# A change to a kernel

A Trainium2 kernel in Tile. Each change is traced through the code before it is run; then its result is given, and at the end why.

## The inputs

From the reference program:

~~~python
D_MODEL = 2048
BATCH = 1
SEQ = 256
DEPTH = 1
HEAD_DIM = 64
BLOCK_Q = 128
SWA_HEADS = 16
SWA_KV_HEADS = 2
SWA_WINDOW = 128
NSA_HEADS = 16
NSA_KV_HEADS = 2
CMP_BLOCK = 32
CMP_STRIDE = 16
CMP_HIDDEN = 256
SEL_BLOCK = 64
SEL_TOPK = 16
SEL_LOCAL = 2
NSA_WINDOW = 512
REL_BUCKETS = 32
REL_MAX_DIST = 4096
REL_HEADS = SWA_HEADS + NSA_HEADS
MEM_LEN = 256
XA_HEADS = 4
XA_HEAD_DIM = 128
D_FF = 4 * D_MODEL
DN_ALPHA = (2.0 * DEPTH) ** 0.25
DN_BETA = (8.0 * DEPTH) ** -0.25
LN_EPS = 1e-5
NEG_INF = -1e30
FORCE_SCORE = 1e4
SPLIT_SIZES = (SWA_HEADS * HEAD_DIM, SWA_KV_HEADS * HEAD_DIM, SWA_KV_HEADS * HEAD_DIM, NSA_HEADS * HEAD_DIM,
               NSA_KV_HEADS * HEAD_DIM, NSA_KV_HEADS * HEAD_DIM, NSA_KV_HEADS * HEAD_DIM,
               NSA_KV_HEADS * HEAD_DIM, NSA_KV_HEADS * HEAD_DIM, NSA_KV_HEADS * HEAD_DIM,
               3 * NSA_HEADS, 2 * D_MODEL)
kernel_name = "hybrid_swa_sink_nsa_gated_deepnorm"
~~~

The reference program's inputs, by name, type and shape:

~~~text
x: float32 [1, 256, 2048]
mem: float32 [1, 256, 2048]
w_in: float32 [1, 2048, 7216]
attn_sinks: float32 [1, 16]
rel_bias_table: float32 [32, 32]
cmp_pos_k: float32 [1, 32, 64]
cmp_w1_k: float32 [1, 2048, 256]
cmp_w2_k: float32 [1, 256, 64]
cmp_pos_v: float32 [1, 32, 64]
cmp_w1_v: float32 [1, 2048, 256]
cmp_w2_v: float32 [1, 256, 64]
w_branch_swa: float32 [1, 1024, 2048]
w_branch_nsa: float32 [1, 1024, 2048]
w_mix_out: float32 [1, 2048, 2048]
ln1_g: float32 [1, 2048]
ln1_b: float32 [1, 2048]
xa_w_q: float32 [1, 2048, 512]
xa_w_kv: float32 [1, 2048, 1024]
xa_w_o: float32 [1, 512, 2048]
ln2_g: float32 [1, 2048]
ln2_b: float32 [1, 2048]
mlp_w1: float32 [1, 2048, 8192]
mlp_w2: float32 [1, 8192, 2048]
ln3_g: float32 [1, 2048]
ln3_b: float32 [1, 2048]
~~~

## The kernel

This version passes the check below. Parts that the changes do not touch are left out, as marked.

~~~python
import math
from contextlib import ExitStack
import numpy as np
import concourse.bass as bass
import concourse.tile as tile
from concourse import mybir
from concourse._compat import with_exitstack
from concourse.masks import make_identity
F32 = mybir.dt.float32
F32R = mybir.dt.float32r
AF = mybir.ActivationFunctionType
OP = mybir.AluOpType
AX = mybir.AxisListType.X
PSUM = bass.MemoryType.PSUM
P = 128
S = 256
D = 2048
KD = D // P
NEG = -1e30
EPS = 1e-5
ALPHA = 2.0 ** 0.25
GELU_C = math.sqrt(2.0 / math.pi)
COL_QA, COL_KA, COL_VA, COL_QB = 0, 1024, 1152, 1280
COL_KC, COL_KS = 2304, 2560
COL_GA, COL_GB = 3120, 5168
RAW_BUFS = 5
AHEAD = 3
CHUNK = 1072
def fp(ap):
    return ap.bitcast(F32)
class Chunk:
    def __init__(self, loads, n, mm, pre=None, with_split=None, post=None, cap=AHEAD, extra=None):
        self.loads, self.n, self.mm = loads, n, mm
        self.pre, self.with_split, self.post, self.cap = pre, with_split, post, cap
        self.extra = extra
class Side:
    def __init__(self):
        self.jobs, self.active, self.locks = [], [], set()
    def add(self, gen, label):
        self.active.append([gen, label, next(gen)])
    def job(self, gen, label):
        self.jobs.append((gen, label))
    def phase(self, which):
        if which == "pe" and self.jobs:
            gen, label = self.jobs.pop(0)
            self.add(gen, label)
        for item in list(self.active):
            if item[2] == which:
                try:
                    item[2] = next(item[0])
                except StopIteration:
                    self.active.remove(item)
    def require(self, *labels):
        while any(i[1] in labels for i in self.active) or any(j[1] in labels for j in self.jobs):
            self.phase("ev")
            self.phase("pe")
    def take(self, name):
        while name in self.locks:
            yield "pe"
        self.locks.add(name)
    def give(self, name):
        self.locks.remove(name)
@with_exitstack
def layer(ctx: ExitStack, tc: tile.TileContext, x, mem, w_in, attn_sinks, rel_bias_table,
          cmp_pos_k, cmp_w1_k, cmp_w2_k, cmp_pos_v, cmp_w1_v, cmp_w2_v, w_branch_swa, w_branch_nsa,
          w_mix_out, ln1_g, ln1_b, xa_w_q, xa_w_kv, xa_w_o, ln2_g, ln2_b, mlp_w1, mlp_w2, ln3_g, ln3_b,
          onehot, umask, blockmask, out):
# ... lines 68 to 70 left out
    side = Side()
    box = {}
    const = ctx.enter_context(tc.tile_pool(name="const", bufs=1))
    stream = ctx.enter_context(tc.tile_pool(name="stream", bufs=1))
    big = ctx.enter_context(tc.tile_pool(name="big", bufs=1))
    psum = ctx.enter_context(tc.tile_pool(name="psum", bufs=1, space=PSUM))
    def slot(i, shape, dt, name):
        return big.tile(shape, dt, tag=f"T{i}", name=name)
    def bank(tag, name, shape=(P, 512), bufs=None):
        return psum.tile(list(shape), F32, tag=tag, name=name, bufs=bufs or (4 if tag == "acc" else 1))
    ident = const.tile([P, P], F32, name="ident")
    make_identity(nc, ident)
    rowmask = const.tile([P, 1], F32, name="rowmask")
    nc.vector.memset(rowmask, 1.0)
    nc.vector.memset(rowmask[0:31], 0.0)
    sinks = const.tile([P, 16], F32, name="sinks")
    mhalf = const.tile([P, 1], F32, name="mhalf")
    nc.vector.memset(mhalf, -0.5)
    stats = const.tile([P, 2, 4, 6], F32, name="stats")
    mv = const.tile([P, 2, 2], F32, name="mv")
    rstd = const.tile([P, 2, 2], F32, name="rstd")
    chunks = []
    def two(ap):
        return ap.rearrange("p (a b) -> p a b", a=2)
    state = {"load": 0, "split": 0}
    raws, hs, ls, consumed = {}, {}, {}, set()
    def emit_load():
        c = state["load"]
        raw = stream.tile([P, CHUNK], F32, tag="raw", name="raw", bufs=RAW_BUFS)
        for dst, src in chunks[c].loads:
            nc.sync.dma_start(out=dst(raw), in_=src)
        raws[c] = raw
        state["load"] += 1
    def emit_loads():
        while state["load"] < len(chunks) and (state["load"] < RAW_BUFS or state["load"] - RAW_BUFS in consumed):
            emit_load()
    def emit_splits(upto):
        while state["split"] <= min(upto, len(chunks) - 1):
# ... lines 109 to 112 left out
            else:
                h, l = (stream.tile([P, CHUNK], F32R, tag=t, name=t, bufs=AHEAD + 1) for t in "hl")
# ... lines 115 to 122 left out
    def run_chunks():
        for i, ch in enumerate(chunks):
            if ch.pre:
                ch.pre()
            emit_loads()
            side.phase("ev")
            emit_splits(i + min(ch.cap, 1 if i < 3 else 2 if i < 6 else AHEAD))
            emit_loads()
            ch.mm(hs[i], ls[i])
            if ch.post:
                ch.post()
            side.phase("pe")
    def row_src(w, k, n0, n):
        return w[k * P:(k + 1) * P, n0:n0 + n]
    def mm_x(acc, xh, xl, h, l, cols, first, last):
        if first or last:
            for (s, b), a in acc.items():
                c0, c1 = cols[b]
                nc.tensor.matmul(a, lhsT=xh(s), rhs=h[:, c0:c1], start=first, stop=False)
                nc.tensor.matmul(a, lhsT=xh(s), rhs=l[:, c0:c1], start=False, stop=False)
                nc.tensor.matmul(a, lhsT=xl(s), rhs=h[:, c0:c1], start=False, stop=last)
            return
        for s in range(2):
            for lhs, rhs in ((xh, h), (xh, l), (xl, h)):
                for b, (c0, c1) in enumerate(cols):
                    nc.tensor.matmul(acc[s, b], lhsT=lhs(s), rhs=rhs[:, c0:c1], start=False, stop=False)
    def mm_w(acc, xh, xl, h, l, first, last, opens=None, closes=None, cols=None):
        for t, a in enumerate(acc):
            c0 = cols[t] if cols else t * P
            c = slice(c0, c0 + P)
            nc.tensor.matmul(a, lhsT=h[:, c], rhs=xh, start=first and (t % 2 == 0 if opens is None else t in opens),
                             stop=False)
            nc.tensor.matmul(a, lhsT=h[:, c], rhs=xl, start=False, stop=False)
            nc.tensor.matmul(a, lhsT=l[:, c], rhs=xh, start=False,
                             stop=last and (t % 2 == 1 if closes is None else t in closes))
    def block_x(w, kt, n0, n, lhs, evac, tags=("acc",) * 4, pre=None, pres=None, with_split=None, rows_last=0, extra=()):
        nb = max(1, n // 512)
        bw = min(n, 512)
# ... lines 161 to 163 left out
        for k0 in range(0, kt, a_k):
            def mm(h, l, k0=k0):
                if k0 == 0:
                    tiles = [bank(tags[j], "acc") for j in range(2 * nb)]
                    box["acc"] = {(s, b): tiles[s * nb + b][:, :bw] for s in range(2) for b in range(nb)}
                if rows_last and k0 >= kt - rows_last:
                    held = box.setdefault("held", [])
                    held.append((k0, h, l))
                    if chunkwise and k0 < kt - 1:
                        for b in range(nb):
                            mm_rows(held[-1:], 0, b)
                    if k0 == kt - 1:
                        for s in range(2):
                            for b in range(nb):
                                mm_rows(held[-1:] if s == 0 and chunkwise else held, s, b)
                                evac({(s, b): box["acc"][s, b]})
                    return
                for a in range(a_k):
                    k = k0 + a
                    xh, xl = lhs(k)
                    mm_x(box["acc"], lambda s: xh[:, s * P:(s + 1) * P], lambda s: xl[:, s * P:(s + 1) * P],
                         h, l, [(a * n + b * bw, a * n + (b + 1) * bw) for b in range(nb)], k == 0, k == kt - 1)
            def mm_rows(held, s, b):
                a = box["acc"][s, b]
                for k, h, l in held:
                    xh, xl = (t[:, s * P:(s + 1) * P] for t in lhs(k))
                    h, l = (t[:, b * bw:(b + 1) * bw] for t in (h, l))
                    nc.tensor.matmul(a, lhsT=xh, rhs=h, start=k == 0, stop=False)
                    nc.tensor.matmul(a, lhsT=xh, rhs=l, start=False, stop=False)
                    nc.tensor.matmul(a, lhsT=xl, rhs=h, start=False, stop=k == kt - 1)
            def post():
                evac({(s, b): box["acc"][s, b] for s in range(2) for b in range(nb)})
            if a_k == 1:
# ... lines 197 to 200 left out
            chunks.append(Chunk(loads, 1024, mm, pre=pres[k0] if pres else pre if k0 == 0 else None,
# ... lines 202 to 204 left out
                                extra=extra[k0 - kt + rows_last] if 0 <= k0 - kt + rows_last < len(extra) else None))
    def block_w(w, n0, n, rhs, evac, tags=("acc",) * 4, pre=None):
        nt = n // P
        a_k = 1024 // n
        box = {}
        for k0 in range(0, KD, a_k):
            def mm(h, l, k0=k0):
                if k0 == 0:
                    tiles = [bank(tags[j], "acc") for j in range((nt + 1) // 2)]
                    box["t"] = tiles
                    box["acc"] = [tiles[t // 2][:, (t % 2) * S:(t % 2 + 1) * S] for t in range(nt)]
                for a in range(a_k):
                    k = k0 + a
                    xh, xl = rhs(k)
                    mm_w(box["acc"], xh, xl, h[:, a * n:(a + 1) * n], l[:, a * n:(a + 1) * n], k == 0, k == KD - 1)
            def post():
                evac(box["t"])
            if a_k == 1:
                loads = [(lambda r: r[:, :n], row_src(w, k0, n0, n))]
            else:
                loads = [(lambda r: r[:, :1024].rearrange("p (a n) -> p a n", a=a_k),
                          w[k0 * P:(k0 + a_k) * P, n0:n0 + n].rearrange("(a p) n -> p a n", p=P))]
            chunks.append(Chunk(loads, 1024, mm, pre=pre if k0 == 0 else None,
                                post=post if k0 + a_k == KD else None))
    flip = {"n": 0}
    def copy_any(out_, in_, scale=None):
        flip["n"] ^= 1
        if flip["n"]:
            if scale is None:
                nc.scalar.copy(out_, in_)
            else:
                nc.scalar.mul(out_, in_, scale)
        else:
            if scale is None:
                nc.vector.tensor_copy(out_, in_)
            else:
                nc.vector.tensor_scalar(out_, in_, scale, None, op0=OP.mult)
    def hilo(h_ap, l_ap, src, scale=None):
        if scale is None:
            nc.scalar.copy(h_ap, src)
            nc.vector.tensor_sub(l_ap, src, fp(h_ap))
        else:
            nc.scalar.mul(h_ap, src, scale)
            nc.vector.scalar_tensor_tensor(l_ap, src, scale, fp(h_ap), op0=OP.mult, op1=OP.subtract)
    def transpose_pairs(src, th, tl, pairs, tag):
        for m in pairs:
            if tag == "mi":
                yield from side.take(tag)
            ps = bank(tag, "tr")
            for k in range(2):
                for s in range(2):
                    c = (2 * m + k) * P
                    nc.tensor.transpose(ps[:, (2 * k + s) * P:(2 * k + s + 1) * P], src[:, s, c:c + P], ident)
            yield "ev"
            hilo(th[:, 2 * m:2 * m + 2, :], tl[:, 2 * m:2 * m + 2, :], ps.rearrange("p (k s) -> p k s", k=2))
            if tag == "mi":
                side.give(tag)
            yield "pe"
    pa_cm = tc.tile_pool(name="pa", bufs=1, reuse_waits="tile")
    pa = pa_cm.__enter__()
    xraw = slot(5, [P, 2, D], F32, "xraw")
    xth = slot(0, [P, KD, S], F32R, "xth")
    xtl = slot(1, [P, KD, S], F32R, "xtl")
    def load_x(c0, c1, eng=nc.sync):
        eng.dma_start(out=xraw[:, :, c0:c1], in_=x[:, c0:c1].rearrange("(s p) n -> p s n", p=P))
    load_x(0, 256)
    tab = pa.tile([32, 32], F32, name="tab")
    early = slot(3, [P, 3200], F32, "early")
    kraw = early[:, :768].rearrange("p (i s) -> p i s", i=3)
    oneh, umsk, usb = (early[:32, 768 + 384 * i:1152 + 384 * i] for i in range(3))
    posd = [early[:32, 1920 + P * i:2048 + P * i] for i in range(2)]
    post = pa.tile([P, 2, 32], F32, name="post")
    w2k = pa.tile([P, 2, P], F32, name="w2k")
    w2v = pa.tile([P, 2, 64], F32, name="w2v")
    bmask = pa.tile([64, 4], F32, name="bmask")
    udram = tc.dram_tile([32, 384], F32, name="udram")
    nc.gpsimd.dma_start(out=tab, in_=rel_bias_table)
    nc.gpsimd.dma_start(out=oneh, in_=onehot)
    nc.gpsimd.dma_start(out=umsk, in_=umask)
    nc.gpsimd.dma_start(out=sinks, in_=attn_sinks[0:1, :].to_broadcast([P, 16]))
    for c in range(512, D, 512):
        load_x(c, c + 512, nc.gpsimd)
    for i, pos in enumerate((cmp_pos_k, cmp_pos_v)):
        for j in range(2):
            nc.gpsimd.dma_start(out=posd[i][:, j * 64:(j + 1) * 64], in_=pos[0])
    for j in range(2):
        nc.gpsimd.dma_start(out=w2k[:, :, j * 64:(j + 1) * 64], in_=cmp_w2_k[0].rearrange("(k p) d -> p k d", p=P))
    nc.gpsimd.dma_start(out=w2v, in_=cmp_w2_v[0].rearrange("(k p) d -> p k d", p=P))
    nc.gpsimd.dma_start(out=bmask, in_=blockmask)
    tbias = {}
    def load_bias(u):
        t = pa.tile([P, 4, S], F32, tag="tbias", name="tbias", bufs=2)
        ud = udram
        nc.gpsimd.dma_start(out=t, in_=bass.AP(tensor=ud.tensor, offset=ud.offset + 4 * u * 384,
                                               ap=[[1, P], [384, 4], [1, S]]))
        tbias[u] = t
    def small_start():
        for _ in range(4):
            yield "pe"
        yield from side.take("mi")
        ps = bank("mi", "ups")
        nc.tensor.matmul(ps[:32, :384], lhsT=tab, rhs=oneh, start=True, stop=True)
        for i in range(2):
            nc.tensor.transpose(ps[:, 384 + 32 * i:416 + 32 * i], posd[i], ident[:32, :32])
        yield "ev"
        nc.vector.tensor_add(usb, ps[:32, :384], umsk)
        nc.vector.tensor_copy(post, ps[:, 384:448].rearrange("p (i j) -> p i j", i=2))
        side.give("mi")
        nc.gpsimd.dma_start(out=udram, in_=usb)
        yield "pe"
        yield "ev"
        load_bias(0)
        load_bias(1)
    hv = pa.tile([P, 2, 432], F32, name="hv")
    gt = pa.tile([P, 2, 48], F32, name="gt")
    kah = pa.tile([P, 2, S], F32R, name="kah")
    kal = pa.tile([P, 2, S], F32R, name="kal")
    ksh = pa.tile([P, 2, 512], F32R, name="ksh")
    ksl = pa.tile([P, 2, 512], F32R, name="ksl")
    blk = slot(4, [P, 2, KD, 32], F32, "blk")
    nc.gpsimd.memset(blk, 0.0)
    hid = {}
    kc = pa.tile([P, 2, 2, 16], F32R, name="kc")
    bd = pa.tile([64, 2, 4, 64], F32, name="bd")
    def xk(k):
        return xth[:, k, :], xtl[:, k, :]
    def kv_loads(k):
        rows = w_in[k * P:(k + 1) * P]
        def halves(ap):
            return ap.rearrange("p (a n) -> p a n", a=2)
        return [(lambda r: halves(r[:, :1024])[:, :, :P], halves(rows[:, COL_KA:COL_KA + 256])),
                (lambda r: r[:, 128:384], rows[:, COL_KC:COL_KC + 256]),
                (lambda r: halves(r[:, 384:896])[:, :, :P], halves(rows[:, COL_KS:COL_KS + 256])),
                (lambda r: r[:, 944:1072], rows[:, COL_KS + 256:COL_KS + 384]),
                (lambda r: r[:, 768:944], rows[:, COL_KS + 384:COL_KS + 560])]
    cbox = {}
    def stacks():
        for i, (kh, kl, c0) in enumerate(((kah, kal, 0), (ksh, ksl, 0), (ksh, ksl, S))):
            for g in range(2):
                src = kraw[64 * g:64 * g + 64, i, :]
                for half in (g, 1 - g):
                    o = slice(64 * half, 64 * half + 64)
                    nc.scalar.mul(kh[o, g, c0:c0 + S], src, 0.125)
                same = fp(kh[64 * g:64 * g + 64, g, c0:c0 + S])
                for half in (g, 1 - g):
                    o = slice(64 * half, 64 * half + 64)
                    nc.vector.scalar_tensor_tensor(kl[o, g, c0:c0 + S], src, 0.125, same, op0=OP.mult,
                                                   op1=OP.subtract)
                yield "ev"
        nc.scalar.activation(gt, hv[:, :, 384:432], AF.Tanh, scale=0.5)
        nc.vector.tensor_scalar(gt, gt, 1.0, None, op0=OP.add)
    def compress_blocks():
        cps = cbox["c"]
        for i in range(2):
            v = cps[:, i * S:(i + 1) * S].rearrange("p (c j t) -> p t j c", j=8, t=2)
            pv = post[:, i, :].rearrange("p (j t) -> p t j", t=2)
            for g in range(2):
                gr = slice(64 * g, 64 * g + 64)
                for t in range(2):
                    for hi in range(2):
                        nc.vector.tensor_add(
                            blk[64 * t:64 * t + 64, i, 8 * hi:8 * hi + 8, 16 * g:16 * g + 15],
                            v[gr, t, :, hi:hi + 15],
                            pv[gr, t, 8 * hi:8 * hi + 8].unsqueeze(2).to_broadcast([64, 8, 15]))
                yield "ev"
    def evac_c(acc):
        nc.vector.tensor_copy(hv[:, 0, :], acc["x0"])
        nc.scalar.copy(kraw[:, 0:2, :], two(acc["w0"]))
        nc.vector.tensor_copy(hv[:, 1, :], acc["x1"])
        nc.scalar.copy(kraw[:, 2, :], acc["w1"][:, :S])
        def first():
            yield "ev"
            yield from compress_blocks()
            side.add(compress(), "compress")
        def second():
            yield "ev"
            yield from stacks()
        side.add(first(), "cblk")
        side.add(second(), "stacks")
    def make_c():
        for k in range(KD):
            def mm(h, l, k=k):
                if k == 0:
                    cbox["acc"] = [bank("acc", "acc") for _ in range(4)]
                    cbox["c"] = bank("o", "acc")
                a = cbox["acc"]
                xh, xl = xk(k)
                first, last = k == 0, k == KD - 1
                mm_x({(0, 0): a[0][:, :432], (1, 0): a[1][:, :432]},
                     lambda s: xh[:, s * P:(s + 1) * P], lambda s: xl[:, s * P:(s + 1) * P], h, l, [(512, 944)],
                     first, last)
                outs = [a[2][:, :S], cbox["c"][:, :S], cbox["c"][:, S:], a[2][:, S:], a[3][:, :S]]
                mm_w(outs, xh, xl, h, l, first, last, (0, 1, 4), (2, 3, 4), (0, 128, 256, 384, 944))
            def post():
                a = cbox["acc"]
                evac_c({"x0": a[0][:, :432], "x1": a[1][:, :432], "w0": a[2], "w1": a[3]})
            chunks.append(Chunk(kv_loads(k), 1072, mm, post=post if k == KD - 1 else None))
    w1s = {}
    def load_cmp():
        for _ in range(6):
            yield "ev"
        for i, w1 in enumerate((cmp_w1_k, cmp_w1_v)):
            w1s[i] = slot((2, 5)[i], [P, KD, S], F32, f"w1s{i}")
            for k in range(0, KD, 4):
                nc.sync.dma_start(out=w1s[i][:, k:k + 4, :],
                                  in_=w1[0][k * P:(k + 4) * P, :].rearrange("(k p) n -> p k n", p=P))
                yield "ev"
    def compress():
        for _ in range(2):
            yield "pe"
        yield from side.take("mi")
        ps = bank("mi", "hid")
        for i in range(2):
            for k in range(KD):
                nc.tensor.matmul(ps[:32, i * S:(i + 1) * S], lhsT=blk[:, i, k, :], rhs=w1s[i][:, k, :],
                                 start=k == 0, stop=k == KD - 1)
                if k % 4 == 3:
                    yield "pe"
        hid["ps"] = ps
        yield from compress_rest()
    def compress_rest():
        yield "ev"
        side.give("mi")
        ps = hid["ps"]
        hx, hq = early[:32, 2176:2688], early[:32, 2688:3200]
        ht = pa.tile([P, 2, 32], F32, name="ht")
        hr = pa.tile([P, 2, 2, 4, 16], F32, name="hr")
        nc.scalar.copy(hx, ps[:32, :])
        nc.vector.tensor_mul(hq, hx, hx)
        nc.vector.tensor_scalar(hq, hq, 0.044715, 1.0, op0=OP.mult, op1=OP.add)
        nc.vector.tensor_mul(hq, hq, hx)
        yield "ev"
        nc.scalar.activation(hq, hq, AF.Tanh, scale=GELU_C)
        nc.vector.scalar_tensor_tensor(hx, hq, 1.0, hx, op0=OP.add, op1=OP.mult)
        yield "pe"
        yield from side.take("mi")
        ps = bank("mi", "hidt")
        for j in range(4):
            nc.tensor.transpose(ps[:, 32 * j:32 * j + 32], hx[:, j * P:(j + 1) * P], ident[:32, :32])
        yield "ev"
        side.give("mi")
        nc.vector.tensor_copy(ht, ps[:, :64].rearrange("p (t c) -> p t c", t=2))
        nc.vector.tensor_copy(hr.rearrange("p k g h c -> p (k g) h c"),
                              ps[:, 64:128].rearrange("p (a c) -> p a c", c=16).unsqueeze(2).to_broadcast([P, 4, 4, 16]))
        yield "pe"
        yield from side.take("mi")
        ps = bank("mi", "kvc")
        for t in range(2):
            nc.tensor.matmul(ps[:, :32], lhsT=w2k[:, t, :], rhs=ht[:, t, :], start=t == 0, stop=t == 1)
        for g in range(2):
            for t in range(2):
                nc.tensor.matmul(ps[:64, 64 + 64 * g:128 + 64 * g],
                                 lhsT=hr[:, t, g].rearrange("p h c -> p (h c)"), rhs=w2v[:, t, :],
                                 start=t == 0, stop=t == 1)
        yield "ev"
        side.give("mi")
        hilo(kc[:, :, 0, :], kc[:, :, 1, :], two(ps[:, :32]), 0.0625)
        for g in range(2):
            nc.vector.scalar_tensor_tensor(bd[:, g], ps[:64, 64 + 64 * g:128 + 64 * g].unsqueeze(1).to_broadcast([64, 4, 64]),
                                           0.5, bmask.unsqueeze(2).to_broadcast([64, 4, 64]), op0=OP.mult, op1=OP.mult)
    def evac_q(i, tiles):
        raw = slot(4 + i, [P, 8, S], F32, f"qraw{i}")
        for b, t in enumerate(tiles):
            copy_any(raw[:, 2 * b:2 * b + 2, :], two(t))
        return raw
    def stack_q(qs, raw):
        for b in range(4):
            yield "ev"
            for e in range(2):
                src = raw[64 * e:64 * e + 64, 2 * b:2 * b + 2, :]
                h_ap = qs[64 * e:64 * e + 64, 4 * b + e:4 * b + e + 3:2, :]
                l_ap = qs[64 * (1 - e):64 * (1 - e) + 64, 4 * b + e:4 * b + e + 3:2, :]
                nc.scalar.copy(h_ap, src)
                (nc.gpsimd if e else nc.vector).tensor_sub(l_ap, src, fp(h_ap))
    qs_a = qs_b = None
    yt = {}
    class Unit:
        pass
    def unit(u):
        n = Unit()
        n.u, n.nsa, n.g, n.h0 = u, u >= 4, (u % 4) // 2, 4 * (u % 4)
        n.qs = qs_b if n.nsa else qs_a
        return n
    def unit_tiles(n):
        for name in ("mx", "nm", "sm", "es"):
            setattr(n, name, pa.tile([P, 16], F32, tag=name, name=name, bufs=4))
    def y_tile(n):
        n.y = pa.tile([P, 2, S], F32, tag="y", name="y", bufs=2)
    def softmax_job(n, qk, regions, pv, sv, sink=None, begin=False, new_o=False, last=False, done=None):
        yield "pe"
        if begin:
            unit_tiles(n)
        lg = bank("lg", "lg")
        for c, w, s, h, rh, rl in qk:
            o = lg[:, c:c + w]
            if len(rh.shape) == 3:
                o = two(o)
            q = n.qs[:, n.h0 + h, s * P:(s + 1) * P]
            nc.tensor.matmul(o, lhsT=q, rhs=rh, start=True, stop=False)
            nc.tensor.matmul(o, lhsT=q, rhs=rl, start=False, stop=True)
        yield "ev"
        p = pa.tile([P, 512], F32, tag="p", name="p", bufs=4)
        for c, w, h, st in regions:
            nc.vector.tensor_tensor_reduce(p[:, c:c + w], lg[:, c:c + w], tbias[n.u][:, h, :w][:, ::-1], 1.0, -3e38,
                                           OP.add, OP.max, n.mx[:, st:st + 1])
        if last:
            if n.u + 2 < 8:
                load_bias(n.u + 2)
        mx, nm, es = sv(n.mx), sv(n.nm), sv(n.es)
        if not n.nsa:
            sk = sinks[:, n.h0 + sink[0]:n.h0 + sink[1]]
            nc.vector.tensor_max(mx, mx, sk)
        nc.vector.tensor_scalar(nm, mx, -1.0, None, op0=OP.mult)
        if not n.nsa:
            nc.vector.tensor_add(es, sk, nm)
# ... lines 520 to 525 left out
        yield "ev"
        yield "pe"
        pt = bank("pt", "pt")
        for i in range(4):
            nc.tensor.transpose(pt[:, i * P:(i + 1) * P], p[:, i * P:(i + 1) * P], ident)
        yield "ev"
        ptt = pa.tile([P, 512], F32, tag="ptt", name="ptt", bufs=3)
# ... lines 533 to 542 left out
        def g():
            yield from side.take("mi")
            ps = bank("mi", "ytr")
            for k in range(2):
                for s in range(2):
                    nc.tensor.transpose(ps[:, (2 * k + s) * P:(2 * k + s + 1) * P], n.y[:, s, k * P:(k + 1) * P], ident)
            yield "ev"
            k0 = 2 * (n.u % 4)
            th, tl = yt["b" if n.nsa else "a"]
            hilo(th[:, k0:k0 + 2, :], tl[:, k0:k0 + 2, :], ps.rearrange("p (k s) -> p k s", k=2), scale)
            side.give("mi")
        return g()
    def bcast(ap, a):
        return ap.unsqueeze(2).to_broadcast([P, a, 64])
# ... lines 557 to 560 left out
        def done():
            yield "ev"
            if "a" not in yt:
                t = slot(4, [P, 2, 8, S], F32R, "yat")
                yt["a"] = (t[:, 0], t[:, 1])
            y_tile(n)
            nc.vector.tensor_add(n.sm[:, 0:8], n.sm[:, 0:8], n.es[:, 0:8])
            nc.vector.reciprocal(n.sm[:, 0:8], n.sm[:, 0:8])
            nc.vector.tensor_mul(n.y.rearrange("p s (h d) -> p (s h) d", d=64), n.o.rearrange("p (a d) -> p a d", d=64),
                                 bcast(n.sm[:, 0:8], 8))
            yield "pe"
            yield from y_out(n, None)
# ... lines 573 to 583 left out
    def cmp_job(n):
# ... lines 585 to 587 left out
        lg = bank("lg", "lgc")
# ... lines 589 to 593 left out
        p = pa.tile([P, 2, 4, 16], F32, tag="pc", name="pc", bufs=2)
        nc.vector.memset(p, NEG)
        lv = lg[:, :S].rearrange("p (s h a c) -> p a s h c", s=2, h=4, a=2)
        t = tbias[n.u]
        for s, w in ((0, 7), (1, 15)):
# ... lines 599 to 602 left out
        cm = pa.tile([P, 3, 8], F32, tag="cm", name="cm", bufs=3)
        nc.vector.reduce_max(cm[:, 0], pv, axis=AX)
        nc.vector.tensor_sub(pv, pv, cm[:, 0].unsqueeze(2).to_broadcast([P, 8, 16]))
        yield "ev"
        pf = p.rearrange("p s h c -> p (s h c)")
# ... lines 608 to 610 left out
        nc.vector.tensor_mul(cm[:, 1].rearrange("p (s h) -> p s h", s=2), cm[:, 1].rearrange("p (s h) -> p s h", s=2),
                             gt.rearrange("p s (h j) -> p j s h", j=3)[:, 0, :, n.h0:n.h0 + 4])
        nc.vector.tensor_mul(cm[:, 1, 0:4], cm[:, 1, 0:4], rowmask.to_broadcast([P, 4]))
        yield "ev"
        yield "pe"
        pt = bank("pt", "ptc")
        for s in range(2):
            nc.tensor.transpose(pt[:64, s * P:(s + 1) * P], pf[:, 64 * s:64 * s + 64], ident)
        yield "ev"
        ptt = pa.tile([P, 512], F32, tag="ptt", name="pttc", bufs=3)
        nc.scalar.copy(ptt[:64, :S], pt[:64, :S])
        yield "ev"
        yield "pe"
        o = bank("o", "oc")
        for s in range(2):
            nc.tensor.matmul(o[:, s * S:(s + 1) * S], lhsT=ptt[:64, s * P:(s + 1) * P],
                             rhs=bd[:, g].rearrange("p h d -> p (h d)"), start=True, stop=True)
        yield "ev"
        y_tile(n)
        nc.vector.tensor_mul(n.y.rearrange("p s (h d) -> p (s h) d", d=64), o.rearrange("p (a d) -> p a d", d=64),
                             bcast(cm[:, 1], 8))
    def nsa_unit(u):
# ... lines 633 to 635 left out
        def gather(s):
            def done():
                yield "ev"
                sl = slice(8 * s, 8 * s + 8)
                sm = n.sm[:, sl]
                nc.vector.reciprocal(sm, sm)
                gv = gt[:, s].rearrange("p (h j) -> p j h", j=3)[:, 1:3, n.h0:n.h0 + 4]
                smv = sm.rearrange("p (b h) -> p b h", b=2)
                nc.vector.tensor_mul(smv, smv, gv)
                tmp = pa.tile([P, 2, S], F32, tag="tmp", name="tmp", bufs=2)
                nc.vector.tensor_mul(tmp.rearrange("p b (h d) -> p (b h) d", d=64),
                                     n.o.rearrange("p (a d) -> p a d", d=64), bcast(sm, 8))
                nc.gpsimd.tensor_add(n.y[:, s], n.y[:, s], tmp[:, 0])
                nc.gpsimd.tensor_add(n.y[:, s], n.y[:, s], tmp[:, 1])
                if s == 0:
                    yield "ev"
                    yield "pe"
                    if "b" not in yt:
                        t = slot(5, [P, 2, 8, S], F32R, "ybt")
                        yt["b"] = (t[:, 0], t[:, 1])
                    yield from y_out(n, 0.5)
            return done
        side.job(cmp_job(n), "nsa")
        for h in range(4):
            side.job(softmax_job(
                n, [(0, 512, 1, h, ksh[:, g, :], ksl[:, g, :])],
                [(b * S, S, h, 8 + 4 * b + h) for b in range(2)],
                [(2 * b + kt, vs[b][kt], 256 * b + 64 * h, kt == 0, kt == 1) for b in range(2) for kt in range(2)],
                lambda t, h=h: t[:, 8 + h:16:4], new_o=h == 0, done=gather(1) if h == 3 else None), "nsa")
        for hp in range(2):
            def rk(t):
                return two(t[:, g, :])[:, :, :P]
            side.job(softmax_job(
                n, [(i * S, S, 0, 2 * hp + i, rk(ksh), rk(ksl)) for i in range(2)],
                [((2 * i + b) * P, P, 2 * hp + i, 4 * b + 2 * hp + i) for i in range(2) for b in range(2)],
                [(2 * i + b, vs[b][0], 256 * b + 64 * (2 * hp + i), True, True) for i in range(2) for b in range(2)],
                lambda t, hp=hp: t[:, 0:8].rearrange("p (b h) -> p b h", b=2)[:, :, 2 * hp:2 * hp + 2],
                new_o=hp == 0, last=hp == 1, done=gather(0) if hp == 1 else None), "nsa")
    def evac_qa(tiles):
        side.require("cblk", "compress")
        raw = evac_q(0, tiles)
        def begin():
            nonlocal qs_a
            qs_a = slot(2, [P, 16, S], F32R, "qs_a")
            yield from stack_q(qs_a, raw)
            yield "ev"
            for u in range(4):
                swa_unit(u)
        side.add(begin(), "swa")
    def evac_qb(tiles):
        raw = evac_q(1, tiles)
        def begin():
            nonlocal qs_b
            qs_b = slot(3, [P, 16, S], F32R, "qs_b")
            yield from stack_q(qs_b, raw)
            yield "ev"
            for u in range(4, 8):
                nsa_unit(u)
        side.add(begin(), "nsa")
    make_c()
    block_w(w_in, COL_QA, 1024, xk, evac_qa)
    block_w(w_in, COL_QB, 1024, xk, evac_qb, pre=lambda: side.require("stacks"))
    def merged():
        if "m" not in box:
            box["m"] = slot(2, [P, 2, D], F32, "merged")
        return box["m"]
    def evac_ga(n0):
        def evac(acc):
            m = merged()
            for (s, b), a in acc.items():
                c = n0 + 512 * b
                nc.scalar.activation(m[:, s, c:c + 512], a, AF.Tanh, scale=0.5)
        return evac
    def evac_ba(n0):
        def evac(acc):
            m = merged()
            for (s, b), a in acc.items():
                c = n0 + 512 * b
                nc.vector.scalar_tensor_tensor(m[:, s, c:c + 512], m[:, s, c:c + 512], 1.0, a, op0=OP.add, op1=OP.mult)
        return evac
    def load_rows(dst, src):
        for c in range(0, D, 512):
            yield "ev"
            nc.sync.dma_start(out=dst[:, :, c:c + 512], in_=src[:, c:c + 512].rearrange("(s p) n -> p s n", p=P))
    def swap_pools():
        side.require("swa", "nsa", "stacks")
        pa_cm.__exit__(None, None, None)
        box["pbcm"] = tc.tile_pool(name="pb", bufs=1, reuse_waits="tile")
        pb = box["pb"] = box["pbcm"].__enter__()
        box["memraw"] = pb.tile([P, 2, D], F32, tag="memraw", name="memraw")
        side.add(load_rows(box["memraw"], mem), "memload")
    def evac_gb(n0):
        def evac(acc):
            for (s, b), a in acc.items():
                t = box["tb", s, b] = box["pb"].tile([P, 512], F32, tag="xptt", name="tb", bufs=4)
                nc.scalar.activation(t, a, AF.Tanh, scale=0.5)
        return evac
    def evac_bb(n0):
        def evac(acc):
            m = merged()
            for (s, b), a in acc.items():
                c = n0 + 512 * b
                t = box["pb"].tile([P, 512], F32, tag="xp", name="gtmp", bufs=3)
                nc.vector.scalar_tensor_tensor(t, box["tb", s, b], 1.0, a, op0=OP.add, op1=OP.mult)
                nc.gpsimd.tensor_add(m[:, s, c:c + 512], m[:, s, c:c + 512], t)
            if n0 == 0:
                box["mth"] = slot(3, [P, KD, S], F32R, "mth")
                box["mtl"] = slot(4, [P, KD, S], F32R, "mtl")
            def g():
                for _ in range(3):
                    yield "pe"
                yield from transpose_pairs(m, box["mth"], box["mtl"], range(n0 // 256, n0 // 256 + 4), "mi")
            side.add(g(), f"mt{n0}")
        return evac
    def yk(name):
        return lambda k: (yt[name][0][:, k, :], yt[name][1][:, k, :])
    for n0 in (0, 1024):
        block_x(w_in, KD, COL_GA + n0, 1024, xk, evac_ga(n0))
        block_x(w_branch_swa[0], 8, n0, 1024, yk("a"), evac_ba(n0), pre=lambda: side.require("swa"))
    for n0 in (0, 1024):
        block_x(w_in, KD, COL_GB + n0, 1024, xk, evac_gb(n0), pre=swap_pools if n0 == 0 else None)
        block_x(w_branch_nsa[0], 8, n0, 1024, yk("b"), evac_bb(n0))
    def bload(dst, src):
        nc.gpsimd.dma_start(out=dst, in_=src[0:1, :].to_broadcast([P, D]))
    def begin_mix():
        side.require("mt0")
        pb = box["pb"]
        box["res"] = slot(0, [P, 2, D], F32, "res")
        side.add(load_rows(box["res"], x), "xload")
        box["kt"] = pb.tile([P, 4, S], F32, name="kt")
        box["v"] = pb.tile([P, 2, 512], F32, name="v")
        box["qt"] = pb.tile([P, 4, S], F32, name="qt")
        box["oth"] = pb.tile([P, 4, S], F32R, name="oth")
        box["otl"] = pb.tile([P, 4, S], F32R, name="otl")
        def memt():
            yield "pe"
            for _ in range(7):
                yield "pe"
            box["meth"] = slot(5, [P, KD, S], F32R, "meth")
            side.require("mt1024")
            box["metl"] = slot(2, [P, KD, S], F32R, "metl")
            yield from transpose_pairs(box["memraw"], box["meth"], box["metl"], range(8), "mi")
        side.add(memt(), "memt")
    def evac_res(n0, scale, after=None):
        def evac(acc):
            r = box["res"]
            for (s, b), a in acc.items():
                c = n0 + 512 * b
                nc.vector.scalar_tensor_tensor(r[:, s, c:c + 512], r[:, s, c:c + 512], scale, a, op0=OP.mult,
                                               op1=OP.add)
            for (s, b), a in acc.items():
                c = n0 + 512 * b
                nc.vector.bn_stats(stats[:, s, c // 512, :], r[:, s, c:c + 512])
            if after:
                after(s, c // 512)
        return evac
    def norm_stats(s, eps):
        nc.vector.bn_aggr(mv[:, s, :], stats[:, s])
        nc.vector.tensor_scalar(mv[:, s, 1:2], mv[:, s, 1:2], eps, None, op0=OP.add)
        nc.gpsimd.tensor_tensor(rstd[:, s, 0:1], mv[:, s, 1:2], mhalf, OP.pow)
    def norm_shift(s):
        nc.vector.scalar_tensor_tensor(rstd[:, s, 1:2], mv[:, s, 0:1], -1.0, rstd[:, s, 0:1], op0=OP.mult, op1=OP.mult)
    def norm_a(s, c0, w, add=None, mul=None):
        v = box["res"][:, s, c0:c0 + w]
        gb = box["gb"]
        nc.scalar.activation(v, v, AF.Identity, scale=rstd[:, s, 0:1], bias=rstd[:, s, 1:2])
        (mul or nc.vector).tensor_mul(v, v, gb[:, 0, c0:c0 + w])
        (add or nc.gpsimd).tensor_add(v, v, gb[:, 1, c0:c0 + w])
    def norm_early(s, c0, w):
        v = box["res"][:, s, c0:c0 + w]
        nc.vector.scalar_tensor_tensor(v, v, mv[:, s, 0:1], box["gb"][:, 0, c0:c0 + w], op0=OP.subtract, op1=OP.mult)
    def norm_late(s, c0, w):
        v = box["res"][:, s, c0:c0 + w]
        nc.vector.scalar_tensor_tensor(v, v, rstd[:, s, 0:1], box["gb"][:, 1, c0:c0 + w], op0=OP.mult, op1=OP.add)
    def norm_t(s, c0, w, tag):
        ps = bank(tag, "ntr")
        for k in range(w // P):
            nc.tensor.transpose(ps[:, k * P:(k + 1) * P], box["res"][:, s, c0 + k * P:c0 + (k + 1) * P], ident)
        return ps
    def norm_c(s, c0, w, ps):
        k0, k1 = c0 // P, (c0 + w) // P
        rows = slice(s * P, (s + 1) * P)
        hilo(box["hth"][:, k0:k1, rows], box["htl"][:, k0:k1, rows], ps[:, :w].rearrange("p (k s) -> p k s", s=P))
    def norm_rest(items, tags):
        def a(j):
            if j < len(items) and items[j][3]:
                norm_a(*items[j][:3])
        yield "pe"
        for j, (s, c, w, _) in enumerate(items):
            ps = norm_t(s, c, w, tags[j % len(tags)])
            yield "ev"
            norm_c(s, c, w, ps)
            a(j + 2)
            yield "pe"
    def mk(k):
        return box["mth"][:, k, :], box["mtl"][:, k, :]
# ... lines 832 to 839 left out
        def g():
            yield "ev"
            items = [(s, 512 * c, 512, True) for c in range(4) for s in range(2)]
            norm_a(*items[0][:3])
            yield "ev"
            norm_a(*items[1][:3])
            yield "ev"
            yield from norm_rest(items, ("lg", "pt"))
        side.add(g(), "ln1")
    def mix_pre():
        side.require("mt1024")
    def mix_half():
        side.require("memt")
        box["gb"] = slot(1, [P, 2, D], F32, "gb1")
        bload(box["gb"][:, 0], ln1_g)
        bload(box["gb"][:, 1], ln1_b)
# ... lines 856 to 859 left out
    def mek(k):
        return box["meth"][:, k, :], box["metl"][:, k, :]
    def hk(k):
        return box["hth"][:, k, :], box["htl"][:, k, :]
    def evac_t(name, scale):
        def evac(tiles):
            for b, t in enumerate(tiles):
                copy_any(box[name][:, 2 * b:2 * b + 2, :], two(t), scale)
            if name == "qt":
                for h in range(4):
                    side.job(xa_job(h), f"xa{h}")
        return evac
    def evac_v(n0):
        def evac(acc):
            for (s, b), a in acc.items():
                copy_any(box["v"][:, s, n0:n0 + a.shape[1]], a)
        return evac
    def xa_job(h):
        pb = box["pb"]
        yield "pe"
        lg = bank("lg", "xlg")
# ... lines 881 to 884 left out
        st = pb.tile([P, 3, 2], F32, tag="xst", name="xst", bufs=4)
        p = pb.tile([P, 2, S], F32, tag="xp", name="xp", bufs=3)
# ... lines 887 to 895 left out
        pt = bank("pt", "xpt")
# ... lines 897 to 900 left out
        ptt = pb.tile([P, 2, S], F32, tag="xptt", name="xptt", bufs=4)
# ... lines 902 to 912 left out
    def pre_wo():
        side.require("xa0")
        box["gb"] = slot(1, [P, 2, D], F32, "gb2")
        bload(box["gb"][:, 0], ln2_g)
        bload(box["gb"][:, 1], ln2_b)
    def after_wo(s, b):
# ... lines 919 to 929 left out
        ps = norm_t(0, 0, 512, "lg")
# ... lines 931 to 934 left out
        def g():
            yield "ev"
            items = [(1, 256, 256, False)]
            norm_a(1, 256, 256)
            norm_a(0, 512, 512)
            yield "ev"
            for c in range(512, D, 512):
                items += [(0, c, 512, True), (1, c, 512, True)]
            yield from norm_rest(items, ("lg", "pt"))
# ... lines 944 to 946 left out
        box["pccm"] = tc.tile_pool(name="pc", bufs=1, reuse_waits="tile")
        box["pc"] = box["pccm"].__enter__()
    def mlp_tiles(f):
        if f == 0:
            side.require("ln2")
            box["a"] = [slot(1, [P, KD, S], F32, "a0"), slot(3, [P, KD, S], F32, "a1"),
                        slot(5, [P, KD, S], F32, "a2"), box["pc"].tile([P, KD, S], F32, name="a3")]
    def ok(k):
        return box["oth"][:, k, :], box["otl"][:, k, :]
    block_x(xa_w_o[0], 4, 0, 1024, ok, evac_res(0, ALPHA),
            pres=[pre_wo] + [lambda h=h: side.require(f"xa{h}") for h in range(1, 4)])
    def spare(j):
        if j == 0:
            box["spare"] = box["pb"].tile([P, 4, 1024], F32R, tag="memraw", name="spare")
        return box["spare"][:, 2 * j], box["spare"][:, 2 * j + 1]
    block_x(xa_w_o[0], 4, 1024, 1024, ok, evac_res(1024, ALPHA, after_wo), rows_last=4,
            extra=[lambda j=j: spare(j) for j in range(2)])
    def evac_a(f):
        def evac(tiles):
            mlp_tiles(f)
            for b, t in enumerate(tiles):
                r = box["pc"].tile([P, 512], F32, tag="relu", name="relu", bufs=4)
                nc.scalar.activation(r, t, AF.Relu)
                k = 8 * f + 2 * b
                nc.gpsimd.tensor_mul(box["a"][k // KD][:, k % KD:k % KD + 2, :], two(r), two(r))
        return evac
    alt = ("lg", "pt", "o", "mi")
    for f in range(8):
        block_w(mlp_w1[0], 1024 * f, 1024, hk, evac_a(f), tags=alt if f % 2 else ("acc",) * 4)
    ahl = {}
    def split_a(k0, n):
        for k in range(k0, k0 + n):
            h = box["pc"].tile([P, S], F32R, tag="ah", name="ah", bufs=8)
            l = box["pc"].tile([P, S], F32R, tag="al", name="al", bufs=8)
            src = box["a"][k // KD][:, k % KD, :]
            nc.scalar.copy(h, src)
            nc.vector.tensor_sub(l, src, fp(h))
            ahl[k] = (h, l)
    def load_gb3():
        box["gb"] = slot(2, [P, 2, D], F32, "gb3")
        bload(box["gb"][:, 0], ln3_g)
        bload(box["gb"][:, 1], ln3_b)
    def store(s, c0, w):
        nc.sync.dma_start(out=out[s * P:(s + 1) * P, c0:c0 + w], in_=box["res"][:, s, c0:c0 + w])
    def finish(s, b):
        if b == 3:
            norm_stats(s, EPS)
        if (s, b) == (1, 3):
# ... lines 995 to 998 left out
            norm_a(1, 512, 512, nc.vector)
            norm_a(1, 1536, 512, nc.gpsimd, nc.gpsimd)
            norm_a(1, 1024, 512, nc.vector)
            for c in (512, 1536, 1024):
                store(1, c, 512)
        elif b == 3 or (s, b) == (1, 2):
            if s == 0:
                norm_shift(0)
            for c in (0, 512) if s == 0 else (1024, 1536):
                norm_a(0, c, 512)
                store(0, c, 512)
    block_x(mlp_w2[0], 64, 0, 1024, lambda k: ahl[k], evac_res(0, ALPHA), with_split=split_a, pre=load_gb3)
    block_x(mlp_w2[0], 64, 1024, 1024, lambda k: ahl[k], evac_res(1024, ALPHA, finish), tags=alt, with_split=split_a,
            rows_last=6, extra=[lambda: [box["pc"].tile([P, 1024], F32R, tag=f"{t}x", name=f"{t}x", bufs=2)
# ... lines 1013 to 1015 left out
    emit_load()
    for c in range(512, D, 512):
        emit_load()
    def x_side():
        yield "pe"
        for m in range(1, 8):
            ps = bank("lg" if m % 2 else "pt", "xtr")
            for k in range(2):
                for s in range(2):
                    c = (2 * m + k) * P
                    nc.tensor.transpose(ps[:, (2 * k + s) * P:(2 * k + s + 1) * P], xraw[:, s, c:c + P], ident)
            yield "ev"
            hilo(xth[:, 2 * m:2 * m + 2, :], xtl[:, 2 * m:2 * m + 2, :], ps.rearrange("p (k s) -> p k s", k=2))
            yield "pe"
    for g in transpose_pairs(xraw, xth, xtl, range(1), "pt"):
        pass
    side.add(x_side(), "x")
    side.add(small_start(), "small")
    side.add(load_cmp(), "cmpload")
    run_chunks()
    box["pccm"].__exit__(None, None, None)
_INS = ["x", "mem", "w_in", "attn_sinks", "rel_bias_table", "cmp_pos_k", "cmp_w1_k", "cmp_w2_k", "cmp_pos_v",
        "cmp_w1_v", "cmp_w2_v", "w_branch_swa", "w_branch_nsa", "w_mix_out", "ln1_g", "ln1_b", "xa_w_q", "xa_w_kv",
        "xa_w_o", "ln2_g", "ln2_b", "mlp_w1", "mlp_w2", "ln3_g", "ln3_b"]
_BUCKET_STARTS = (16, 23, 32, 46, 64, 91, 128, 182)
def _shape_constants():
    dist = np.arange(384) - 127
    onehot = np.zeros((32, 384), np.float32)
    for i, d in enumerate(dist):
        if 0 <= d < S:
            onehot[d if d < 16 else 15 + sum(d >= s for s in _BUCKET_STARTS), i] = 1.0
    umask = np.zeros((32, 384), np.float32)
    umask[:, dist < 0] = NEG
    umask[:16, dist >= 128] = NEG
    blockmask = np.kron(np.eye(4, dtype=np.float32), np.ones((16, 1), np.float32))
    return {"onehot": onehot, "umask": umask, "blockmask": blockmask}
def kernel(**inputs):
    import concourse.bacc as _bacc
    from concourse.bass_utils import run_bass_kernel_spmd as _run
    inputs = {**{n: inputs[n] for n in _INS}, **_shape_constants()}
    nc = _bacc.Bacc("TRN2", target_bir_lowering=False, num_devices=1)
    arrays, args = {}, []
    for name, a in inputs.items():
        a = np.ascontiguousarray(a)
        arrays[f"in_{name}_dram"] = a
        args.append(nc.dram_tensor(f"in_{name}_dram", a.shape, mybir.dt.from_np(a.dtype), kind="ExternalInput").ap())
    args.append(nc.dram_tensor("out_0_dram", (1, S, D), F32, kind="ExternalOutput").ap())
# ... lines 1063 to 1067 left out
~~~

## The check

Each version is built for the chip and then run in the instruction-level simulator with its race detector on. The run must end, and the outputs must be finite and agree with the reference within bounds. A version can fail by a data race, a semaphore race, a deadlock, NaN or inf, wrong values, a read of memory that it has not written, or a refusal by the build. The simulator fills memory that was never written with NaN and refuses most reads of bytes that still belong to an earlier tile. Tile gives a tile its slot at its first write; tiles of one tag take their slots in the order in which the code first writes them, while other ready work may be reordered; a deadlock over slots is found when the kernel is built. The race detector takes semaphore waits and drains, with what follows from them, as order. Queue order serves between TensorE's matmuls and transposes, except in the row-tile case below; on another engine it does not order a compute instruction's write after an earlier compute instruction's read, whatever the distance. It also counts as data races, when nothing orders them, two engines on one PSUM bank and 32-partition quadrant, reads included; two matmuls from different row tiles of one tiling mode into one bank and quadrant; and two Pool instructions in which different Q7 cores both read or both write the same 16 partitions, the cores being counted from each operand's start partition. A wait on an engine's compute instruction covers its earlier compute instructions. Most reads of SBUF or PSUM bytes last written under another tensor's name are refused, padding included.

## Change 1, to the kernel above

~~~diff
--- before.py
+++ after.py
@@ -25,6 +25,7 @@
 COL_GA, COL_GB = 3120, 5168
 RAW_BUFS = 5
 AHEAD = 3
+CMP_AT = 4
 CHUNK = 1072
 def fp(ap):
     return ap.bitcast(F32)
@@ -321,7 +322,11 @@
     kal = pa.tile([P, 2, S], F32R, name="kal")
     ksh = pa.tile([P, 2, 512], F32R, name="ksh")
     ksl = pa.tile([P, 2, 512], F32R, name="ksl")
-    blk = slot(4, [P, 2, KD, 32], F32, "blk")
+    blk = slot(2, [P, 2, KD, 32], F32, "blk")
+    bst = slot(4, [P, KD, P], F32R, "bst")
+    sel = pa.tile([P, 32], F32, name="sel")
+    for i in range(4):
+        nc.gpsimd.tensor_copy(sel[32 * i:32 * i + 32], ident[32 * i:32 * i + 32, 32 * i:32 * i + 32])
     nc.gpsimd.memset(blk, 0.0)
     hid = {}
     kc = pa.tile([P, 2, 2, 16], F32R, name="kc")
@@ -367,6 +372,8 @@
                             v[gr, t, :, hi:hi + 15],
                             pv[gr, t, 8 * hi:8 * hi + 8].unsqueeze(2).to_broadcast([64, 8, 15]))
                 yield "ev"
+            hilo(bst[:, :, 64 * i:64 * i + 32], bst[:, :, 64 * i + 32:64 * i + 64], blk[:, i])
+            yield "ev"
     def evac_c(acc):
         nc.vector.tensor_copy(hv[:, 0, :], acc["x0"])
         nc.scalar.copy(kraw[:, 0:2, :], two(acc["w0"]))
@@ -375,7 +382,6 @@
         def first():
             yield "ev"
             yield from compress_blocks()
-            side.add(compress(), "compress")
         def second():
             yield "ev"
             yield from stacks()
@@ -399,53 +405,50 @@
                 a = cbox["acc"]
                 evac_c({"x0": a[0][:, :432], "x1": a[1][:, :432], "w0": a[2], "w1": a[3]})
             chunks.append(Chunk(kv_loads(k), 1072, mm, post=post if k == KD - 1 else None))
-    w1s = {}
-    def load_cmp():
-        for _ in range(6):
-            yield "ev"
-        for i, w1 in enumerate((cmp_w1_k, cmp_w1_v)):
-            w1s[i] = slot((2, 5)[i], [P, KD, S], F32, f"w1s{i}")
-            for k in range(0, KD, 4):
-                nc.sync.dma_start(out=w1s[i][:, k:k + 4, :],
-                                  in_=w1[0][k * P:(k + 4) * P, :].rearrange("(k p) n -> p k n", p=P))
-                yield "ev"
+    def make_cmp():
+        def chunk(i, k0):
+            def mm(h, l):
+                if i == 0 and k0 == 0:
+                    hid["ps"] = bank("lg", "hid")
+                o = hid["ps"][:, i * S:(i + 1) * S]
+                for a in range(4):
+                    k = k0 + a
+                    for part in (h, l):
+                        nc.tensor.matmul(o, lhsT=bst[:, k, :], rhs=part[:, a * S:(a + 1) * S],
+                                         start=k == 0 and part is h, stop=k == KD - 1 and part is l)
+            w1 = (cmp_w1_k, cmp_w1_v)[i][0]
+            return Chunk([(lambda r: r[:, :1024].rearrange("p (a n) -> p a n", a=4),
+                           w1[k0 * P:(k0 + 4) * P, :].rearrange("(a p) n -> p a n", p=P))], 1024, mm,
+                         pre=lambda: side.require("cblk"),
+                         post=(lambda: side.add(compress(), "compress")) if i == 1 and k0 == KD - 4 else None)
+        return [chunk(i, k0) for i in range(2) for k0 in range(0, KD, 4)]
     def compress():
-        for _ in range(2):
-            yield "pe"
+        yield "ev"
+        hs_ = early[:, 2176:2688]
+        nc.scalar.copy(hs_[:, :S], hid["ps"][:, :S])
+        nc.vector.tensor_copy(hs_[:, S:], hid["ps"][:, S:])
+        yield "pe"
         yield from side.take("mi")
-        ps = bank("mi", "hid")
-        for i in range(2):
-            for k in range(KD):
-                nc.tensor.matmul(ps[:32, i * S:(i + 1) * S], lhsT=blk[:, i, k, :], rhs=w1s[i][:, k, :],
-                                 start=k == 0, stop=k == KD - 1)
-                if k % 4 == 3:
-                    yield "pe"
-        hid["ps"] = ps
-        yield from compress_rest()
-    def compress_rest():
+        ps = bank("mi", "hidt")
+        for j in range(4):
+            r = slice(64 * (j // 2), 64 * (j // 2) + 64)
+            nc.tensor.matmul(ps[:, 32 * j:32 * j + 32], lhsT=hs_[r, j * P:(j + 1) * P], rhs=sel[r], start=True, stop=True)
         yield "ev"
         side.give("mi")
-        ps = hid["ps"]
-        hx, hq = early[:32, 2176:2688], early[:32, 2688:3200]
-        ht = pa.tile([P, 2, 32], F32, name="ht")
-        hr = pa.tile([P, 2, 2, 4, 16], F32, name="hr")
-        nc.scalar.copy(hx, ps[:32, :])
+        hx, hq = early[:, 2688:2816], early[:, 2816:2944]
+        nc.scalar.copy(hx, ps[:, :P])
         nc.vector.tensor_mul(hq, hx, hx)
         nc.vector.tensor_scalar(hq, hq, 0.044715, 1.0, op0=OP.mult, op1=OP.add)
         nc.vector.tensor_mul(hq, hq, hx)
         yield "ev"
         nc.scalar.activation(hq, hq, AF.Tanh, scale=GELU_C)
-        nc.vector.scalar_tensor_tensor(hx, hq, 1.0, hx, op0=OP.add, op1=OP.mult)
-        yield "pe"
-        yield from side.take("mi")
-        ps = bank("mi", "hidt")
-        for j in range(4):
-            nc.tensor.transpose(ps[:, 32 * j:32 * j + 32], hx[:, j * P:(j + 1) * P], ident[:32, :32])
-        yield "ev"
-        side.give("mi")
-        nc.vector.tensor_copy(ht, ps[:, :64].rearrange("p (t c) -> p t c", t=2))
+        ht = pa.tile([P, 2, 32], F32, name="ht")
+        hr = pa.tile([P, 2, 2, 4, 16], F32, name="hr")
+        nc.vector.scalar_tensor_tensor(ht.rearrange("p t c -> p (t c)"), hq[:, :64], 1.0, hx[:, :64], op0=OP.add,
+                                       op1=OP.mult)
+        nc.vector.scalar_tensor_tensor(hx[:, 64:], hq[:, 64:], 1.0, hx[:, 64:], op0=OP.add, op1=OP.mult)
         nc.vector.tensor_copy(hr.rearrange("p k g h c -> p (k g) h c"),
-                              ps[:, 64:128].rearrange("p (a c) -> p a c", c=16).unsqueeze(2).to_broadcast([P, 4, 4, 16]))
+                              hx[:, 64:].rearrange("p (a c) -> p a c", c=16).unsqueeze(2).to_broadcast([P, 4, 4, 16]))
         yield "pe"
         yield from side.take("mi")
         ps = bank("mi", "kvc")
@@ -672,7 +675,6 @@
                 lambda t, hp=hp: t[:, 0:8].rearrange("p (b h) -> p b h", b=2)[:, :, 2 * hp:2 * hp + 2],
                 new_o=hp == 0, last=hp == 1, done=gather(0) if hp == 1 else None), "nsa")
     def evac_qa(tiles):
-        side.require("cblk", "compress")
         raw = evac_q(0, tiles)
         def begin():
             nonlocal qs_a
@@ -694,6 +696,8 @@
         side.add(begin(), "nsa")
     make_c()
     block_w(w_in, COL_QA, 1024, xk, evac_qa)
+    for i, ch in enumerate(make_cmp()):
+        chunks.insert(KD + CMP_AT + 1 + 2 * i, ch)
     block_w(w_in, COL_QB, 1024, xk, evac_qb, pre=lambda: side.require("stacks"))
     def merged():
         if "m" not in box:
@@ -1031,7 +1035,6 @@
         pass
     side.add(x_side(), "x")
     side.add(small_start(), "small")
-    side.add(load_cmp(), "cmpload")
     run_chunks()
     box["pccm"].__exit__(None, None, None)
 _INS = ["x", "mem", "w_in", "attn_sinks", "rel_bias_table", "cmp_pos_k", "cmp_w1_k", "cmp_w2_k", "cmp_pos_v",
~~~

### Trace

1. The hunks, in order.
- `CMP_AT = 4`: insertion offset.
- `blk` moves from tag T4 to T2. New `bst` [128,16,128] F32R on T4. New `sel` [128,32] in `pa`, filled by four GpSimd copies from `ident`.
- `compress_blocks`: a `hilo` from `blk[:, i]` into `bst` columns 64i..64i+63.
- `first()` no longer starts `compress`.
- `load_cmp` (T2, T5, sync DMAs) is replaced by `make_cmp`: eight streamed chunks, matmuls into bank "lg".
- `compress`: two copies from "lg" into `early[:, 2176:2688]`, four matmuls into bank "mi", gelu on `early[:, 2688:2944]`.
- `evac_qa` loses `side.require("cblk", "compress")`.
- The eight chunks are inserted among the QA chunks; `cmpload` is removed.

2. Chunk positions. `make_c` fills 0..15 and QA fills 16..31, one chunk per k since `a_k = 1024 // 1024 = 1`. Inserts go to 21 + 2i: 21, 23, ..., 35. QA0..QA4 are at 16..20, cmp0 at 21, QA5 at 22, cmp1 at 23, cmp3 at 27, cmp4 at 29, cmp7 at 35, QA12..QA15 at 36..39. Every index is within the list when inserted. `post` of cmp7 (i=1, k0=12) adds `compress` at chunk 35; `evac_qa` runs at chunk 39.

3. The `sel` copies. Copy i reads `ident[32i:32i+32, 32i:32i+32]` and writes `sel[32i:32i+32]`. Input and output start at the same partition and the four ranges are disjoint, so two copies never touch the same 16 partitions. Both operands are SBUF, legal for GpSimd. `sel[p, c]` is 1 where c = p mod 32, and all 128 partitions are written before the first read in `compress`.

4. Slots T2 and T4. T2 order: `blk` (memset at the start), `qs_a` (after chunk 39), `merged`. `blk` is last read by the `hilo` in "cblk", which `pre=lambda: side.require("cblk")` finishes by chunk 21. T4 order: `bst` (first written in "cblk"), `qraw0` (chunk 39), `yat`. `bst` is last read at chunk 35, before `qraw0` is written. `bst` is 16·128·4 = 8 KiB, equal to `qraw0` at 8·256·4, and `blk` is 4 KiB, under `qs_a` at 16 KiB. No tag grows and no slot cycle forms here.

5. Is `bst` fully written? i=0: high part to columns 0..31, low part to 32..63. i=1: 64..95 and 96..127. `blk[:, i]` is [128,16,32], matching. Columns 15 and 31 of `blk` keep the memset zero. All of `bst` is written under its own name.

6. Accumulation in "lg". `lhsT=bst[:, k, :]` gives 128 output partitions, and `o` is 256 columns. Group i=0 opens with `start` at k=0, part h (chunk 21) and closes at k=15, part l (chunk 27). Group i=1 opens at chunk 29. The Trainium skill, page "PSUM — Partial Sum Buffer", states that a first matmul clears the written-bits of the whole bank but leaves the data. Group 0 is complete by then, so columns 0..255 survive. The QA matmuls in between use the "acc" banks. The earlier "lg" user, `x_side`, takes two phases per m for m = 1..7 and ends long before chunk 21. The lines of `emit_splits` that split these chunks are left out. For i=0 the useful rows are 0..63 (hi then lo of the k blocks), for i=1 rows 64..127; `r` in `compress` picks exactly these, and `sel[r]` adds row c to row c+32. The arithmetic holds.

7. The two evacuating copies. After chunk 35, the "ev" phase of chunk 36 emits, back to back:
`nc.scalar.copy(hs_[:, :S], hid["ps"][:, :S])`
`nc.vector.tensor_copy(hs_[:, S:], hid["ps"][:, S:])`
Do two engines read one bank and quadrant at once? Both read all four quadrants of the tile `hid`, at disjoint columns, and no data dependency links them. The check counts such a pair as a race, reads included, unless a wait orders it. Tile serializes any pair of two different engines on one bank of one tile, so a wait is placed between these two. The same rule covers the scalar read of `ps[:, :P]` later. This suspicion closes on Tile's cross-engine bank tracking.

8. The four matmuls into "mi", run by hand. `r = slice(64 * (j // 2), 64 * (j // 2) + 64)`.
- j=0: `lhsT=hs_[0:64, 0:128]`, `rhs=sel[0:64]`, out `ps[:, 0:32]`.
- j=1: `hs_[0:64, 128:256]`, `sel[0:64]`, out `ps[:, 32:64]`.
- j=2: `hs_[64:128, 256:384]`, `sel[64:128]`, out `ps[:, 64:96]`.
- j=3: `hs_[64:128, 384:512]`, `sel[64:128]`, out `ps[:, 96:128]`.
Each has K=64, M=128, N=32, so all four share one tiling mode. The Trainium skill, page "TensorE: Matmul & The Clock Gate", states that the row position of a tile follows the start partition of `lhsT` and `rhs`, and that matmuls on distinct row groups run concurrently. So j=0,1 sit on the row tile at 0 and j=2,3 on the row tile at 64. All write partitions 0..127 of the single tile `ps = bank("mi", "hidt")`, byte columns 0..511 of one 2 KiB bank, all four quadrants.

9. What orders j=1 and j=2? They are adjacent in the TensorE queue, with no `yield` inside the loop. Tile gives two TensorE instructions queue order only, and the check does not accept queue order across row tiles. Could a wait for the operands supply the order? j=2 waits on the vector copy that wrote `hs_[:, S:]`. That copy follows the "lg" matmuls and the scalar copy of step 7, but depends on nothing written by j=0 or j=1, so no wait on their completion follows from it. The Trainium skill's PSUM page warns that two TensorE writes from different row tiles into one bank and quadrant raise the collision error, and that disjoint columns do not help. The old code used `ident[:32, :32]` and `hx` from partition 0 for all four transposes, a single row tile. The pair j=1, j=2 is a bank conflict with no order between them.

10. Remaining places. `hx` (2688..2815) and `hq` (2816..2943) are written on all 128 partitions before being read, and do not overlap `hs_` or `posd` (ending at 2176). `ht` takes columns 0..63 (t, c) and `hr` columns 64..127, the layout of the old `hidt`. The removed `require`: `compress` runs "ev" at 36, "pe" at 36 if "mi" is free, "ev" at 37 and 38, "pe" at 38, "ev" at 39, so `kc` and `bd` are emitted long before the NSA jobs, and `early` (T3) is finished before `qs_b`. "lg" is released at chunk 36, ahead of the first `softmax_job`. Pool `pa` grows by the 128 bytes of `sel` per partition.

11. Weighing. Slots, coverage, written-bits and values close in steps 3 to 7 and 10. The fault of steps 8 and 9 does not depend on the schedule: two row tiles of one mode write bank "mi" with queue order only. No printed line points to a build refusal ahead of it. The forecast is that the version builds and the race detector stops at matmul j=2 of `compress` with a PSUM bank conflict.

Verdict before the run: it fails with a data race (chance of passing: 9 in 100).

### Result

The version failed with a data race.

~~~text
PsumBankConflict: PSUM bank conflict (core 0): PE WRITE(hidt_1288) and the earlier PE WRITE(hidt_1288) both use PSUM bank 7, partitions 0-31, and nothing orders them: the earlier instruction is PE instruction #749 and engine PE is only synchronized with PE instructions through #723. PSUM collision: two Tensor Engine matmuls from different row tiles (stationary operands at SBUF partitions 0 and 64, tiling mode 64x128) write the same PSUM bank quadrant (partitions 0-127 and 0-127) without ordering. The PE array runs different row tiles of one tiling mode concurrently; on trn2 this is NRT error 1004 (PSUM_COLLISION) at 4 or more fp32 columns per matmul and silently wrong sums at 1-2 columns.
Prior Instruction I-1290 :  PE Matmult out=[dt.float32@hidt_1288_set+32:[[512, 128], [1, 32]]] in=[dt.float32@sel_122_set:[[32, 64], [1, 32]], dt.float32@early_91_set+2304:[[3200, 64], [1, 128]]] start_tensor_calc=True stop_tensor_calc=True tile_size=(64, 128) tile_position=(0, 0) 
Current Instruction I-1291 :  PE Matmult wait:S[DVE_49]>=87 out=[dt.float32@hidt_1288_set+64:[[512, 128], [1, 32]]] in=[dt.float32@sel_122_set+2048:[[32, 64], [1, 32]], dt.float32@early_91_set+207232:[[3200, 64], [1, 128]]] start_tensor_calc=True stop_tensor_calc=True tile_size=(64, 128) tile_position=(64, 0) 
~~~

## Trying a fix

Steps 8 and 9 found it: I-1290 is j=1, stationary rows from partition 0, and I-1291 is j=2, rows from 64, both mode 64x128 into `hidt` in bank 7. All four matmuls need one row tile, with the unused half selected away by zeros.

~~~diff
--- before.py
+++ after.py
@@ -325,7 +325,8 @@
     blk = slot(2, [P, 2, KD, 32], F32, "blk")
     bst = slot(4, [P, KD, P], F32R, "bst")
-    sel = pa.tile([P, 32], F32, name="sel")
+    sel = pa.tile([P, 2, 32], F32, name="sel")
+    nc.vector.memset(sel, 0.0)
     for i in range(4):
-        nc.gpsimd.tensor_copy(sel[32 * i:32 * i + 32], ident[32 * i:32 * i + 32, 32 * i:32 * i + 32])
+        nc.vector.tensor_copy(sel[32 * i:32 * i + 32, i // 2, :], ident[32 * i:32 * i + 32, 32 * i:32 * i + 32])
     nc.gpsimd.memset(blk, 0.0)
     hid = {}
@@ -432,6 +433,6 @@
         ps = bank("mi", "hidt")
         for j in range(4):
-            r = slice(64 * (j // 2), 64 * (j // 2) + 64)
-            nc.tensor.matmul(ps[:, 32 * j:32 * j + 32], lhsT=hs_[r, j * P:(j + 1) * P], rhs=sel[r], start=True, stop=True)
+            nc.tensor.matmul(ps[:, 32 * j:32 * j + 32], lhsT=hs_[:, j * P:(j + 1) * P], rhs=sel[:, j // 2, :],
+                             start=True, stop=True)
         yield "ev"
         side.give("mi")
~~~

All four matmuls contract 128 partitions in one row tile, so queue order serves. The other half of `hs_` is finite, since `bst` is complete before the first compress chunk, and meets zeros in `sel`. The selector grows from 128 to 256 bytes per partition, and its memset and copies share the vector engine with Tile's waits. The remaining risk is a later fault in the moved compress work, never reached by the stopped run. Chance of passing: 83 in 100.

The patched version passed the check.

The run confirms that one row tile with a zero-padded `sel` passes; the patched version was not run on a chip. The patch cures the fault and keeps the streamed chunks. It gives up the two 64-row tiles and their possible overlap. "All four matmuls need one row tile" is false: separate banks or a wait on the earlier matmul would also do. The selector's move from GpSimd to the vector engine was not tested alone, so its need is unproven.

## Why change 1 failed

The deciding rule is in the Trainium skill, page "PSUM — Partial Sum Buffer": different row tiles must not write one bank at the same time, and software has to order them. The transposes that this loop replaced all read from partition 0, one row tile, so queue order served. A chip would be harmed: at 32 columns per matmul, page and message both give error 1004 (not run on a chip).

The trace in hindsight. Steps 8 and 9 decided it, and the message bears out both the pair and the missing order. Step 7 rested on builder behaviour rather than a kernel line; the two copies out of `hid["ps"]` stand unchanged in the patched version, so the simulator accepts them. Step 10's phase counts for `compress` rested on "mi" being free; the patched version also lacks `side.require("cblk", "compress")`, which settles that doubt for the simulator only. The build did not refuse the kernel.

To carry over. When a change adds matmuls whose `lhsT` and `rhs` start at different partitions (here 0 and 64, K=64), list the bank and the 32-partition quadrants each one writes: different row tiles of one tiling mode that share a bank and quadrant need separate PSUM banks or quadrants, or a wait that covers the earlier matmul or an explicit drain between them, since disjoint columns and queue order do not protect them. Zero-padding the selector to full K, so that a single row tile remains, also serves.
